# A change to a kernel

A Trainium2 kernel in Tile. Each change is traced through the code before it is run; then its result is given, and at the end why.

## The inputs

From the reference program:

~~~python
D_MODEL = 1024
BATCH = 1
SEQ = 1024
DEPTH = 1
MEM_LEN = 256
EPS = 1e-6
LRU_WIDTH = 512
LRU_BLOCKS = 8
LRU_BLOCK = LRU_WIDTH // LRU_BLOCKS
CONV_WIDTH = 4
LRU_C = 8.0
MLA_HEADS = 8
QK_NOPE = 64
QK_ROPE = 32
QK_HEAD = QK_NOPE + QK_ROPE
V_DIM = 64
Q_LORA = 256
KV_LORA = 128
MLA_WIDTH = MLA_HEADS * V_DIM
ROPE_THETA = 10000.0
Q_BLOCK = 128
MIX_WIDTH = LRU_WIDTH + MLA_WIDTH
OFF_Y = LRU_WIDTH
OFF_CQ = 2 * LRU_WIDTH
OFF_CKV = OFF_CQ + Q_LORA
OFF_KR = OFF_CKV + KV_LORA
IN_COLS = OFF_KR + QK_ROPE
MEM_HEADS = 4
MEM_HEAD_DIM = 128
MEM_WIDTH = MEM_HEADS * MEM_HEAD_DIM
D_FF = 2816
FFN_CONV = 3
kernel_name = "hybrid_rglru_mla_memxattn_convffn_encoder"
~~~

The reference program's inputs, by name, type and shape:

~~~text
x: float32 [1, 1024, 1024]
mem: float32 [1, 256, 1024]
positions: int32 [1, 1024]
attn_norm: float32 [1, 1024]
w_in: float32 [1, 1024, 1440]
lru_conv_w: float32 [1, 2, 4, 512]
lru_conv_b: float32 [1, 2, 512]
lru_w_a: float32 [1, 2, 8, 64, 64]
lru_b_a: float32 [1, 2, 512]
lru_w_i: float32 [1, 2, 8, 64, 64]
lru_b_i: float32 [1, 2, 512]
lru_lambda: float32 [1, 2, 512]
q_a_norm: float32 [1, 256]
w_uq: float32 [1, 256, 768]
kv_a_norm: float32 [1, 128]
w_ukv: float32 [1, 128, 1024]
mla_q_norm: float32 [1, 96]
mla_k_norm: float32 [1, 96]
lru_out_norm: float32 [1, 512]
mla_out_norm: float32 [1, 512]
w_out: float32 [1, 1024, 1024]
mem_attn_norm: float32 [1, 1024]
mem_norm: float32 [1, 1024]
w_mem_q: float32 [1, 1024, 512]
w_mem_kv: float32 [1, 1024, 1024]
mem_q_norm: float32 [1, 128]
mem_k_norm: float32 [1, 128]
w_mem_o: float32 [1, 512, 1024]
ffn_norm: float32 [1, 1024]
w_up: float32 [1, 1024, 5632]
ffn_conv_w: float32 [1, 3, 5632]
ffn_conv_b: float32 [1, 5632]
w_down: float32 [1, 2816, 1024]
~~~

## The kernel

This version passes the check below. Parts that the changes do not touch are left out, as marked.

~~~python
import math
from contextlib import ExitStack
import numpy as np
import concourse.bass as bass
import concourse.tile as tile
from concourse import mybir
from concourse.masks import make_identity
from concourse._compat import with_exitstack
F32 = mybir.dt.float32
F32R = mybir.dt.float32r
I32 = mybir.dt.int32
AF = mybir.ActivationFunctionType
ALU = mybir.AluOpType
AX = mybir.AxisListType
PSUM = bass.MemoryType.PSUM
S = 1024
D = 1024
P = 128
NT = S // P
KD = D // P
LRU = 512
NJ = LRU // P
HEADS = 8
NOPE = 64
ROPE = 32
HALF = ROPE // 2
QKH = NOPE + ROPE
VD = 64
QL = 256
KVL = 128
OFF_CQ = 2 * LRU
LAT = QL + KVL + ROPE
MEM = 256
MH = 4
MHD = 128
MW = MH * MHD
DFF = 2816
NF = DFF // P
EPS = 1e-6
INV_FREQ = [float.fromhex(v) for v in (
# ... lines 41 to 44 left out
def parts(c, bits, n):
    out = []
    for _ in range(n - 1):
        if c == 0.0:
            out.append(0.0)
            continue
        m, e = math.frexp(c)
        h = math.ldexp(round(math.ldexp(m, bits)), e - bits)
        out.append(h)
        c -= h
    out.append(float(np.float32(c)))
    return out
TWO_PI = 2.0 * math.pi
PI_HI = 6.28318530717958647692
TP = parts(PI_HI, 12, 3)
def wrapped(v):
    from decimal import Decimal, getcontext
    getcontext().prec = 60
    tp = Decimal("6.28318530717958647692528676655900576839433879875021164194989")
    r = Decimal(v) % tp
    return float(r - tp if r > tp / 2 else r)
C0 = parts(wrapped(4096), 12, 2)
C1 = parts(wrapped(4096 * 1024), 12, 2)
MAGIC = 12582912.0
@with_exitstack
def trunk_layer(ctx: ExitStack, tc: tile.TileContext, a: dict, out: bass.AP):
    nc = tc.nc
    act, dve, pool, pe = nc.scalar, nc.vector, nc.gpsimd, nc.tensor
    const = ctx.enter_context(tc.tile_pool(name="const", bufs=1))
    big = ctx.enter_context(tc.tile_pool(name="big", bufs=4, side="right", reuse_waits="tile"))
    psA = ExitStack()
    pb2 = psA.enter_context(tc.tile_pool(name="pb2", bufs=2, space=PSUM, reuse_waits="tile"))
    pb1 = psA.enter_context(tc.tile_pool(name="pb1", bufs=4, space=PSUM, reuse_waits="tile"))
    abcd = ExitStack()
    wp = abcd.enter_context(tc.tile_pool(name="wp", bufs=12, reuse_waits="tile"))
    lrs = ExitStack()
    lrup = lrs.enter_context(tc.tile_pool(name="lrup", bufs=1, reuse_waits="tile"))
    ident = const.tile([P, P], F32, name="ident")
    make_identity(nc, ident)
    ones = const.tile([P, 2], F32, name="ones")
    pool.memset(ones, 1.0)
    nhalf = const.tile([P, 16], F32, name="nhalf")
    pool.memset(nhalf, -0.5)
    def f(t):
        return t.bitcast(F32)
    def mm(ps, l, r, start, stop):
        return pe.matmul(ps, lhsT=l, rhs=r, start=start, stop=stop)
    def mm3(ps, lh, ll, rh, rl, start, stop):
        mm(ps, lh, rh, start, False)
        mm(ps, lh, rl, False, False)
        return mm(ps, ll, rh, False, stop)
    def wload(load):
        raw = wp.tile([P, 1024], F32, tag="raw", bufs=2, name="raw")
        load(raw)
        return raw
    def wunit(load, n=1024, gains=None, eng="pool"):
        raw = wload(load)
        return wsplit(raw, n, gains, eng)
    def wsplit(raw, n=1024, gains=None, eng="pool"):
        hi = wp.tile([P, 1024], F32R, tag="w", name="whi")
        lo = wp.tile([P, 1024], F32R, tag="w", name="wlo")
        w = n // len(gains) if gains else n
        for i in range(n // w):
            sl = slice(i * w, (i + 1) * w)
            if eng == "pool":
                if gains:
                    pool.tensor_scalar(raw[:, sl], raw[:, sl], gains[i], 0.0, ALU.mult, ALU.add)
                pool.tensor_scalar(hi[:, sl], raw[:, sl], 1.0, 0.0, ALU.mult, ALU.add)
                pool.tensor_sub(lo[:, sl], raw[:, sl], f(hi)[:, sl])
            elif gains:
                act.activation(hi[:, sl], raw[:, sl], AF.Copy, scale=gains[i])
                dve.scalar_tensor_tensor(lo[:, sl], raw[:, sl], gains[i], f(hi)[:, sl], ALU.mult, ALU.subtract)
            else:
                act.activation(hi[:, sl], raw[:, sl], AF.Copy)
                dve.tensor_sub(lo[:, sl], raw[:, sl], f(hi)[:, sl])
        return hi, lo
    def rsqrt(dst, ss, n):
        pool.tensor_scalar(dst, ss, 1.0 / n, EPS, ALU.mult, ALU.add)
        return pool.tensor_tensor(dst, dst, nhalf[:, :dst.shape[-1]], ALU.pow)
    def pairs(raw, src):
        nc.sync.dma_start(raw.rearrange("p (k c) -> p k c", k=2), src.rearrange("(k p) c -> p k c", p=P))
    w_in = a["w_in"][0]
    def w_in_load(c0):
        def load(raw):
            nc.sync.dma_start(raw.rearrange("p (k c) -> p k c", k=KD),
                              w_in[:, c0:c0 + P].rearrange("(k p) c -> p k c", p=P))
        return wload(load)
    bcs = ExitStack()
    bc = bcs.enter_context(tc.tile_pool(name="bc", bufs=1, reuse_waits="tile"))
    ab = ExitStack()
    tp = ab.enter_context(tc.tile_pool(name="tp", bufs=2, reuse_waits="tile"))
    sm = ab.enter_context(tc.tile_pool(name="sm", bufs=2, reuse_waits="tile"))
    gba = tp.tile([P, D], F32, tag="xr", bufs=2, name="gba")
    xts = []
    for t in range(NT):
        xt = tp.tile([P, D], F32, tag=("xf", "xf", "th0", "th0", "th1", "th1", "th1", "a")[t],
# ... lines 141 to 148 left out
    hT = [[big.tile([P, KD, 512], F32R, tag="big", name=f"hT{h}{s}") for s in range(2)] for h in range(2)]
    scr = lrup.tile([P, NJ, S], F32, tag="lru", name="scr")
    for t in range(NT):
        xt = xts[t]
        ss = sm.tile([P, 1], F32, tag="ss", bufs=4, name="ss")
        act.activation(scr[:, t % 4, :], xt, AF.Square, accum_out=ss)
        rs = sm.tile([P, 1], F32, tag="rs", bufs=4, name="rs")
# ... lines 156 to 162 left out
        for q in range(2):
            ps = pb1.tile([P, 512], F32, tag="b1", name="psx")
# ... lines 165 to 170 left out
    RR = tp.tile([P, 6, P], F32, tag="xr", bufs=2, name="RR")
# ... lines 172 to 175 left out
    def addrows(name, ap, n, w=P):
        r = pos[0]
        rows[name] = r
        pos[0] += n
        nc.sync.dma_start(R1[r:r + n, :w], ap)
# ... lines 181 to 195 left out
    pcols = const.tile([P, P], F32, name="pcols")
    pt = pb1.tile([P, 512], F32, tag="b1", name="ptp")
    pe.transpose(pt[:, :P], R1, ident)
    dve.tensor_copy(pcols, pt[:, :P])
    def col(name, i=0):
        r = rows[name] + i
        return pcols[:, r:r + 1]
    def cols(name, n):
        r = rows[name]
        return pcols[:, r:r + n]
    pool.memset(pcols[NOPE:QKH, rows["q_g"]:rows["q_g"] + 2], 1.0)
    kgs = const.tile([P, 1], F32, name="kgs")
    pool.tensor_scalar(kgs, pcols[:, rows["k_g"]:rows["k_g"] + 1], QKH ** -0.5, 0.0, ALU.mult, ALU.add)
    fcw = const.tile([P, 4 * 44], F32, name="fcw")
# ... lines 210 to 213 left out
    pt = pb1.tile([P, 512], F32, tag="b1", name="ptp2")
# ... lines 215 to 223 left out
    pt = pb1.tile([P, 512], F32, tag="b1", name="ptpos")
    pe.transpose(pt[:, :NT], posf, ident[:NT, :NT])
    posc = const.tile([P, NT], F32, name="posc")
    dve.tensor_copy(posc, pt[:, :NT])
    hb = const.tile([P, 16], F32, name="hb")
    pool.tensor_scalar(hb, cols("b_a", 16), 0.5, 0.0, ALU.mult, ALU.add)
    sp4 = const.tile([P, 16], F32, name="sp4")
# ... lines 231 to 253 left out
    sp2 = const.tile([P, 8], F32, name="sp2")
    pool.tensor_scalar(sp2, sp4[:, :8], 0.5, 0.0, ALU.mult, ALU.add)
    def in_proj(c0):
# ... lines 257 to 260 left out
        ps = pb2.tile([P, S], F32, tag="b2", name="psin")
# ... lines 262 to 268 left out
    lru = lrup.tile([P, NJ, S], F32, tag="lru", name="lru")
    wg = {}
    def gate_unit(jj):
        def load(raw):
            pool.memset(raw, 0.0)
            rv = raw.rearrange("p (j d g c) -> p j d g c", j=2, d=2, g=2)
            for b in range(2):
                for gi, nm in enumerate(("lru_w_a", "lru_w_i")):
                    for d in range(2):
                        nc.sync.dma_start(
                            rv[64 * b:64 * b + 64, :, d, gi, 64 * b:64 * b + 64],
                            a[nm][0, d].rearrange("(j b) p c -> b p j c", b=2)[b][:, 2 * jj:2 * jj + 2, :])
        wg[jj] = wunit(load)
    ssl = const.tile([P, NT], F32, name="ssl")
    ssm = const.tile([P, NT], F32, name="ssm")
    krss = bc.tile([P, NT], F32, name="krss")
    rqC = bc.tile([P, NT, ROPE], F32, name="rqC")
    rqS = bc.tile([P, NT, ROPE], F32, name="rqS")
    krs = bc.tile([P, NT, ROPE], F32, name="krs")
    def group_rs(dst, sq):
        ps = pb1.tile([P, 512], F32, tag="b1", name="pss")
        for t in range(NT):
            pe.matmul(ps[:, 2 * t:2 * t + 2], lhsT=sq[:, t * P:(t + 1) * P], rhs=ones, start=True, stop=True)
        dve.tensor_copy(dst, ps[:, :2 * NT].rearrange("p (t two) -> p t two", two=2)[:, :, 0])
        rsqrt(dst, dst, LRU)
    def xr_stage(j):
        ps = in_proj(j * P)
        xr = tp.tile([P, S + 6], F32, tag="xr", bufs=2, name="xr")
        pool.memset(xr[:, 0:3], 0.0)
        pool.memset(xr[:, S + 3:S + 6], 0.0)
        act.activation(xr[:, 3:S + 3], ps, AF.Copy)
        return xr
    def y_stage(j):
        ps = in_proj(LRU + j * P)
        y = lru[:, j, :]
        act.activation(y, ps, AF.Copy)
        t = tp.tile([P, S], F32, tag="yt", bufs=1, name="yt")
        dve.scalar_tensor_tensor(t, y, 0.044715, y, ALU.mult, ALU.mult)
        dve.scalar_tensor_tensor(t, t, 1.0, y, ALU.add, ALU.mult)
        act.activation(t, t, AF.Tanh, scale=math.sqrt(2.0 / math.pi))
        dve.scalar_tensor_tensor(y, t, 1.0, y, ALU.add, ALU.mult)
    def lru_stage(j, xr):
        hs = []
        for d in range(2):
            i = d * 4 + j
            xf = tp.tile([P, S], F32, tag="xf", name="xf")
# ... lines 315 to 319 left out
            xh = tp.tile([P, S], F32R, tag="th0", name="xh")
            xl = tp.tile([P, S], F32R, tag="th1", bufs=4, name="xl")
# ... lines 322 to 325 left out
            for h in range(2):
                for g in range(2):
                    ps = pb1.tile([P, 512], F32, tag="b1", name="psg")
# ... lines 329 to 332 left out
            thr = tp.tile([P, S], F32, tag="th0", name="thr")
            thi = tp.tile([P, S], F32, tag="th1", bufs=4, name="thi")
# ... lines 335 to 338 left out
            av = tp.tile([P, S], F32, tag="a", name="av")
# ... lines 340 to 349 left out
            else:
                dve.tensor_tensor_scan(h[:, ::-1], av[:, ::-1], thi[:, ::-1], 0.0, ALU.mult, ALU.add)
            hs.append(h)
        pool.tensor_add(hs[0], hs[0], hs[1])
        y = lru[:, j, :]
        dve.scalar_tensor_tensor(y, hs[0], 0.5, y, ALU.mult, ALU.mult)
    wl_ = []
    def lat_units():
        for kk in range(4):
            def load(raw, kk=kk):
                nc.sync.dma_start(raw[:, :2 * LAT].rearrange("p (k c) -> p k c", k=2),
                                  w_in[kk * 2 * P:(kk + 1) * 2 * P, OFF_CQ:OFF_CQ + LAT].rearrange("(k p) c -> p k c", p=P))
            wl_.append(wunit(load, 2 * LAT))
    cns = sm.tile([P, NT, LAT], F32, tag="cns", bufs=1, name="cns")
    def latents(t):
        h, o = t // 4, (t % 4) * P
        ps = pb2.tile([P, S], F32, tag="b2", name="pslat")
        for k in range(KD):
            wh, wl = wl_[k // 2]
            c = (k % 2) * LAT
            mm3(ps[:, :LAT], hT[h][0][:, k, o:o + P], hT[h][1][:, k, o:o + P],
                wh[:, c:c + LAT], wl[:, c:c + LAT], k == 0, k == KD - 1)
        cn = cns[:, t]
        act.activation(cn, ps[:, :LAT], AF.Copy)
        s2 = sm.tile([P, 2], F32, tag="s2", name="s2")
# ... lines 375 to 378 left out
        pool.tensor_tensor(s2, s2, nhalf[:, :2], ALU.pow)
        dve.tensor_scalar(cn[:, :QL], cn[:, :QL], s2[:, 0:1], None, ALU.mult)
        dve.tensor_scalar(cn[:, QL:QL + KVL], cn[:, QL:QL + KVL], s2[:, 1:2], None, ALU.mult)
    def rotated(dst, src, tmp, i, t0, n, nh):
        C = rC[i][:, t0:t0 + n, :].unsqueeze(2).to_broadcast([P, n, nh, ROPE])
        for a_, b_ in ((0, HALF), (HALF, 0)):
            Sb = rS[i][:, t0:t0 + n, a_:a_ + HALF].unsqueeze(2).to_broadcast([P, n, nh, HALF])
            pool.tensor_tensor(tmp[:, :, :, a_:a_ + HALF], src[:, :, :, b_:b_ + HALF], Sb, ALU.mult)
        pool.tensor_tensor(dst, src, C, ALU.mult)
        pool.tensor_add(dst, dst, tmp)
    def rope_tables():
        rtt = tp.tile([P, 8, NT * HALF], F32, tag="yt", bufs=1, name="rtt")
        invf = rtt[:, 7, 64:64 + HALF]
        for i, v in enumerate(INV_FREQ):
            pool.memset(invf[:, i:i + 1], v)
        ang = rtt[:, 6]
# ... lines 395 to 398 left out
        def rint(dst, src, scale):
            dve.tensor_scalar(dst, src, scale, MAGIC, ALU.mult, ALU.add)
            dve.tensor_scalar(dst, dst, -MAGIC, None, ALU.add)
        def reduce2pi(v, tmp):
            rint(tmp, v, 1.0 / TWO_PI)
            for c in TP:
                dve.scalar_tensor_tensor(v, tmp, -c, v, ALU.mult, ALU.add)
# ... lines 406 to 409 left out
        dve.scalar_tensor_tensor(n0, n1, -1024.0, n, ALU.mult, ALU.add)
        dve.tensor_scalar(v1, n1, C1[0], None, ALU.mult)
        dve.tensor_scalar(v0, n0, C0[0], None, ALU.mult)
        for v in (ang, v1, v0):
            reduce2pi(v, tmp)
# ... lines 415 to 420 left out
        dve.tensor_scalar(ang, ang, PI32, -PI32, ALU.min, ALU.max)
        dve.tensor_scalar(v0, ang, -1.0, None, ALU.mult)
        dve.tensor_tensor(v0, v0, ang, ALU.min)
        dve.tensor_scalar(v0, v0, float(np.float32(math.pi / 2)), None, ALU.add)
        act.activation(v1, ang, AF.Sin)
        act.activation(v0, v0, AF.Sin)
        grow = rtt[:, 7, :64].rearrange("p (a b) -> p a b", a=2)
        nc.sync.dma_start(grow[:, 0, :], a["mla_q_norm"][0, NOPE:QKH].partition_broadcast(P))
        nc.sync.dma_start(grow[:, 1, :], a["mla_k_norm"][0, NOPE:QKH].partition_broadcast(P))
        rC, rS = [], []
        for i in range(2):
            if i == 0:
                C, T = rqC, rqS
            else:
                C = krs
                T = sm.tile([P, NT, ROPE], F32, tag="rS", bufs=1, name="rS")
# ... lines 437 to 443 left out
            dve.tensor_mul(T[:, :, HALF:], s3, g1)
            rC.append(C)
            rS.append(T)
        return rC, rS
    xrs = {0: xr_stage(0)}
# ... lines 449 to 466 left out
    for kk in range(2):
        def load(raw, kk=kk):
            nc.sync.dma_start(raw[:, :768], a["w_uq"][0, kk * P:(kk + 1) * P, :])
        wuq.append(wunit(load, 768, [col("qa_g", kk)]))
    wukv = wunit(lambda raw: nc.sync.dma_start(raw, a["w_ukv"][0]), 1024, [col("kva_g")])
    hp = [big.tile([P, 4096], F32, tag="big", name=f"hp{p}") for p in range(4)]
    hq = [t[:, :1536].rearrange("p (t h c) -> p t h c", t=NT, h=2) for t in hp]
    hkv = [t[:, 1536:3584].rearrange("p (t h c) -> p t h c", t=NT, h=2) for t in hp]
    rq, rk, rqk = {}, {}, {}
    half = NT // 2
    def inv_root(r, tmp):
        y, b = tmp
        dve.tensor_scalar(y.bitcast(I32), r.bitcast(I32), 1, None, ALU.logical_shift_right)
        dve.tensor_scalar(y.bitcast(I32), y.bitcast(I32), -1, 0x5f3759df, ALU.mult, ALU.add)
        for k in range(3):
            dve.tensor_tensor(b, r, y, ALU.mult)
            dve.scalar_tensor_tensor(b, b, -0.5, y, ALU.mult, ALU.mult)
            dve.scalar_tensor_tensor(y if k < 2 else r, b, 1.5, y, ALU.add, ALU.mult)
    def head_stats(p, th, tmp):
        if th == 0:
            rqk[p] = bc.tile([P, 2, NT, 2], F32, tag="rqk", bufs=2, name="rqk")
            rq[p], rk[p] = rqk[p][:, 0], rqk[p][:, 1]
        sl = slice(th * half, (th + 1) * half)
        q, kv = hq[p][:, sl], hkv[p][:, sl]
        sk = tmp([P, half, 2, QKH], "sqk")
        act.activation(sk[:, :, :, :NOPE], kv[:, :, :, :NOPE], AF.Square, scale=QKH ** -0.5)
        dve.reduce_sum(rk[p][:, sl], sk[:, :, :, :NOPE], axis=AX.X)
        dve.tensor_tensor(rk[p][:, sl], rk[p][:, sl], krss[:, sl].unsqueeze(2).to_broadcast([P, half, 2]), ALU.add)
        sq = tmp([P, half, 2, QKH], "sqk")
        act.activation(sq, q, AF.Square, scale=QKH ** -0.5)
        dve.reduce_sum(rq[p][:, sl], sq, axis=AX.X)
        dve.tensor_scalar(rq[p][:, sl], rq[p][:, sl], EPS, None, ALU.add)
        qrot = q[:, :, :, NOPE:]
        rotated(qrot, qrot, sq[:, :, :, :ROPE], 0, th * half, half, 2)
    def head_roots(p, th, tmp):
        t32 = tmp([P, 2, 2, half, 2], "t32")
        inv_root(rqk[p][:, :, th * half:(th + 1) * half, :], (t32[:, 0], t32[:, 1]))
    sacc = {}
    def chunks(n=4):
        return [slice(i * S // n, (i + 1) * S // n) for i in range(n)]
    def squares(key, src, first, acc, tmp, last=False):
        if first:
            sacc[key] = acc([P, S], "acc")
            act.activation(sacc[key], src, AF.Square)
        else:
            t = tmp([P, S], "acct")
            act.activation(t, src, AF.Square)
            if last:
                dve.tensor_add(sacc[key], sacc[key], t)
                return
            for c in chunks():
                pool.tensor_add(sacc[key][:, c], sacc[key][:, c], t[:, c])
    def tp_tile(tag, bufs):
        return lambda shape, name: tp.tile(shape, F32, tag=tag, bufs=bufs, name=name)
    mT = [[wp.tile([P, 4, MEM], F32R, tag="w", name="mT") for _ in range(2)]
          for q in range(2)]
    def mem_rows(m):
        mr = tp.tile([P, D], F32, tag="xf", name="mr")
        nc.sync.dma_start(mr, a["mem"][0, m * P:(m + 1) * P, :])
        ss = sm.tile([P, 1], F32, tag="ss", bufs=4, name="ss")
        rs = sm.tile([P, 1], F32, tag="rs", bufs=4, name="rs")
        act.activation(tp.tile([P, D], F32, tag="th1", bufs=4, name="msq"), mr, AF.Square, accum_out=ss)
        rsqrt(rs, ss, D)
        dve.tensor_scalar(mr, mr, rs, None, ALU.mult)
        for q in range(2):
            ps = pb1.tile([P, 512], F32, tag="b1", name="psm")
# ... lines 533 to 539 left out
    for t in range(NT):
        cn = cns[:, t]
        pc = pb1.tile([P, 512], F32, tag="b1", name="psc")
        for i in range(3):
            pe.transpose(pc[:, i * P:(i + 1) * P], cn[:, i * P:(i + 1) * P], ident)
        chl = tp.tile([P, 2, 384], F32R, tag="xr", name="chl")
# ... lines 546 to 548 left out
        pk = pb2.tile([P, 2, 512], F32, tag="b2", name="pk")
# ... lines 550 to 554 left out
        pq = pb2.tile([P, 2, 512], F32, tag="b2", name="pq")
# ... lines 556 to 562 left out
        if t == 0:
            kraw = cns[:, :, QL + KVL:].unsqueeze(2)
            ktmp = tp.tile([P, NT, ROPE], F32, tag="yt", bufs=1, name="ktmp")
# ... lines 566 to 579 left out
    def mem_kv_half(n):
        pkv = [pb1.tile([P, 512], F32, tag="b1", name="pkv") for _ in range(2)]
        for kk in range(4):
            wh, wl = wunit(lambda raw: pairs(raw, a["w_mem_kv"][0, kk * 2 * P:(kk + 1) * 2 * P, n * 512:(n + 1) * 512]),
                           1024, [col("mem_n", 2 * kk), col("mem_n", 2 * kk + 1)], "ad")
            for k2 in range(2):
                k = kk * 2 + k2
                th, tl = mT[k // 4]
                c = k2 * 512
                for m in range(2):
                    with tc.issue_after(last_q.ins):
                        mm3(pkv[m], th[:, k % 4, m * P:(m + 1) * P], tl[:, k % 4, m * P:(m + 1) * P],
                            wh[:, c:c + 512], wl[:, c:c + 512], k == 0, k == KD - 1)
        for m in range(2):
            if n == 0:
                kvr.append(wp.tile([P, 1024], F32, tag="w", name="kvr"))
            act.activation(kvr[m][:, n * 512:(n + 1) * 512], pkv[m], AF.Copy)
    mem_kv_half(0)
    ab.close()
    cs = ExitStack()
    cp = cs.enter_context(tc.tile_pool(name="cp", bufs=2, reuse_waits="tile"))
    mix = {}
    mla_f = {}
    for tag, bufs, n in (("acc", 1, S), ("acct", 1, S), ("mo", 2, S), ("ot", 1, 4 * P), ("vt", 2, S)):
        cp.tile([P, n], F32, tag=tag, bufs=bufs, name=tag)
    def cp_tile(tag):
        return lambda shape, name: cp.tile(shape, F32, tag=tag, bufs=1, name=name)
    later = []
    def to_mix(name, srcs, fast=False):
        m = big.tile([P, 2, 2, S], F32R, tag="big", name=name)
        for i, s in enumerate(srcs):
            if fast:
                act.activation(m[:, 0, i, :], s, AF.Copy)
                dve.tensor_sub(m[:, 1, i, :], s, f(m)[:, 0, i, :])
            else:
                for c in chunks():
                    hi, lo = m[:, 0, i, c], m[:, 1, i, c]
                    later.append(lambda hi=hi, v=s[:, c]: pool.tensor_scalar(hi, v, 1.0, 0.0, ALU.mult, ALU.add))
                    later.append(lambda hi=hi, lo=lo, v=s[:, c]: pool.tensor_sub(lo, v, f(hi)))
        return m
    NQ = HEADS * NT
    vts, kTs, qTs, prs, pTs, pos_ = {}, {}, {}, {}, {}, {}
    def tr96(src, gcol, dst):
        ps = pb1.tile([P, 512], F32, tag="b1", name="ps96")
        for i in range(4):
            pe.transpose(ps[:QKH, i * P:(i + 1) * P], src[:, i, :], ident)
        act.activation(dst[:, 0, :], ps[:QKH, :], AF.Copy, scale=gcol)
        dve.scalar_tensor_tensor(dst[:, 1, :], ps[:QKH, :], gcol, f(dst)[:, 0, :], ALU.mult, ALU.subtract)
    def prep_v(H):
        vt = cp.tile([P, NT, 2, VD], F32R, tag="vt", name="vt")
        v = hkv[H // 2][:, :, H % 2, NOPE:]
        pool.tensor_scalar(vt[:, :, 0, :], v, 1.0, 0.0, ALU.mult, ALU.add)
        for c in (slice(0, half), slice(half, NT)):
            pool.tensor_sub(vt[:, c, 1, :], v[:, c], f(vt)[:, c, 0, :])
        vts[H] = vt
    kns = {}
    def prep_kn(H, th):
        p, hh = H // 2, H % 2
        sl = slice(th * half, (th + 1) * half)
        if th == 0:
            kns[H] = cp.tile([P, NT, QKH], F32, tag="kn", bufs=1, name="kn")
        kn = kns[H][:, sl]
        rb = rk[p][:, sl, hh:hh + 1]
        pool.tensor_tensor(kn[:, :, :NOPE], hkv[p][:, sl, hh, :NOPE], rb.to_broadcast([P, half, NOPE]), ALU.mult)
        pool.tensor_tensor(kn[:, :, NOPE:], krs[:, sl], rb.to_broadcast([P, half, ROPE]), ALU.mult)
    def prep_k(H, n):
        if n == 0:
            kTs[H] = cp.tile([QKH, 2, S], F32R, tag="kT", name="kT")
        tr96(kns[H][:, n * 4:n * 4 + 4], kgs[:QKH], kTs[H][:, :, n * 512:(n + 1) * 512])
    def prep_q(H, n):
        qTs[H, n] = cp.tile([QKH, 2, 512], F32R, tag="qT", name="qT")
        tr96(hq[H // 2][:, n * 4:n * 4 + 4, H % 2, :], col("q_g")[:QKH], qTs[H, n])
    def scores(s):
# ... lines 653 to 655 left out
        psS = pb2.tile([P, S], F32, tag="b2", name="psS")
# ... lines 657 to 659 left out
        st = cp.tile([P, 4], F32, tag="st", bufs=4, name="st")
        dve.tensor_reduce(st[:, 0:1], psS, AX.X, ALU.max, negate=True)
        r = rq[H // 2][:, i, H % 2:H % 2 + 1]
        dve.tensor_scalar(st[:, 1:2], st[:, 0:1], r, None, ALU.mult)
        pr = cp.tile([P, S], F32, tag="pr", bufs=3, name="pr")
        act.activation(pr, psS, AF.Exp, bias=st[:, 1:2], scale=r, accum_out=st[:, 2:3])
# ... lines 666 to 669 left out
    def turn(s):
        qi = s % 2
        if qi == 0:
            pTs[s // 2] = [[wp.tile([P, 4, 2 * P], F32R, tag="w", name="pT") for _ in range(2)] for _ in range(2)]
        pr = prs.pop(s)
        for n in range(2):
            ps = pb1.tile([P, 512], F32, tag="b1", name="psT")
# ... lines 677 to 682 left out
    def values(u, part):
# ... lines 684 to 686 left out
        if part == 0:
            pos_[u] = pb1.tile([P, 512], F32, tag="b1", name="po")
        po = pos_[u][:, :2 * P]
        th, tl = pTs[u][part]
        for k in range(4):
            mm(po, vt[:, part * 4 + k], th[:, k, :], part == 0 and k == 0, False)
            mm(po, vt[:, part * 4 + k], tl[:, k, :], False, part == 1 and k == 3)
        if part == 0:
            return
        if qq == 0 and hh == 0:
            mla_f[p] = cp.tile([P, S], F32, tag="mo", bufs=2, name="mo")
        mo = mla_f[p]
        ot = cp.tile([P, 2, 2 * P], F32, tag="ot", bufs=1, name="ot")[VD * hh:VD * hh + VD]
# ... lines 700 to 722 left out
    for s in range(NQ + 2):
# ... lines 724 to 728 left out
        if s >= 2:
            values((s - 2) // 2, s % 2)
        with tc.issue_after(scaled[min(s + 1, NQ - 1)].ins):
            for fn in later[:2]:
                fn()
        del later[:2]
        if H + 1 < HEADS:
# ... lines 736 to 743 left out
            if i == 3:
                prep_q(H + 1, 0)
            if H % 2 == 0 and H + 2 < HEADS and i in (0, 1):
                head_stats(H // 2 + 1, i, cp_tile("acct"))
                head_roots(H // 2 + 1, i, cp_tile("acct"))
# ... lines 749 to 751 left out
    mkv = lrup.tile([P, 4096], F32R, tag="lru", name="mkv")
    mkT = mkv[:, :2048].rearrange("p (s h m) -> p s h m", s=2, h=MH)
    mv = mkv[:, 2048:].rearrange("p (s m c) -> p s m c", s=2, m=2)
    cs.close()
    bcs.close()
    xps = ExitStack()
    xp = xps.enter_context(tc.tile_pool(name="xp", bufs=NT, side="right", reuse_waits="tile"))
    ds_ = ExitStack()
    dp = ds_.enter_context(tc.tile_pool(name="dp", bufs=1, reuse_waits="tile"))
    x2 = [xp.tile([P, D], F32, tag="x2", name=f"x2_{t}") for t in range(NT)]
    for t in range(NT):
        x2_load = nc.sync.dma_start(x2[t], a["x"][0, t * P:(t + 1) * P, :])
    def mixpart(k):
        m = mix[("lru0", "lru1", "mla0", "mla1")[k // 2]]
        return m[:, 0, k % 2, :], m[:, 1, k % 2, :]
    def w_out_unit(half, kk):
        g = "lru_g" if kk < 2 else "mla_g"
        return wunit(lambda raw: pairs(raw, a["w_out"][0, kk * 2 * P:(kk + 1) * 2 * P, half * 512:(half + 1) * 512]),
                     1024, [col(g, (kk % 2) * 2), col(g, (kk % 2) * 2 + 1)], "ad")
    def out_proj(half, t, wo, groups=(0, 1), wide=False):
        for grp in groups:
            if wide:
                ps = pb2.tile([P, S], F32, tag="b2", name="psPw")[:, :512]
            else:
                ps = pb1.tile([P, 512], F32, tag="b1", name="psP")
            for k in range(4):
                kk = grp * 4 + k
                mh, ml = mixpart(kk)
                wh, wl = wo[kk // 2]
                c = (kk % 2) * 512
                mm3(ps, mh[:, t * P:(t + 1) * P], ml[:, t * P:(t + 1) * P], wh[:, c:c + 512], wl[:, c:c + 512],
                    k == 0, k == 3)
            xs = x2[t][:, half * 512:(half + 1) * 512]
            r = (ssl, ssm)[grp][:, t:t + 1]
            added.append(dve.scalar_tensor_tensor(xs, ps, r, xs, ALU.mult, ALU.add))
    added = []
    last_rs = []
    def normed(src, gb):
        ns = dp.tile([P, 2], F32, tag="nss", bufs=2, name="nss")
        ss, rs = ns[:, 0:1], ns[:, 1:2]
        xs = dp.tile([P, D], F32, tag="xs", bufs=2, name="nxs")
        act.activation(xs, src, AF.Square, accum_out=ss)
        last_rs.append(rsqrt(rs, ss, D))
        if gb is None:
            dve.tensor_scalar(xs, src, rs, None, ALU.mult)
        else:
            dve.scalar_tensor_tensor(xs, src, rs, gb, ALU.mult, ALU.mult)
        return xs
    def turned(xs, dst, o):
        for q in range(2):
            ps = pb1.tile([P, 512], F32, tag="b1", name="psn")
            for k in range(4):
                kk = q * 4 + k
                pe.transpose(ps[:, k * P:(k + 1) * P], xs[:, kk * P:(kk + 1) * P], ident)
            pv = ps.rearrange("p (k c) -> p k c", k=4)
            dh, dl = dst(q)
            dh = dh[:, :, o:o + P]
            act.activation(dh, pv, AF.Copy)
            dve.tensor_sub(dl[:, :, o:o + P], pv, f(dh))
    def headnorm(ps):
        s4 = dp.tile([P, MH], F32, tag="s4", bufs=2, name="s4")
        qn = dp.tile([P, MW], F32, tag="qn", bufs=2, name="qn")
        act.activation(qn, ps, AF.Square)
        dve.reduce_sum(s4, qn.rearrange("p (h c) -> p h c", c=MHD), axis=AX.X)
        rsqrt(s4, s4, MHD)
        dve.tensor_tensor(qn.rearrange("p (h c) -> p h c", c=MHD), ps.rearrange("p (h c) -> p h c", c=MHD),
                          s4.unsqueeze(2).to_broadcast([P, MH, MHD]), ALU.mult)
        return qn
    def headT(qn, g, dh, dl):
        pt = pb1.tile([P, 512], F32, tag="b1", name="pst")
        for h in range(MH):
            pe.transpose(pt[:, h * P:(h + 1) * P], qn[:, h * P:(h + 1) * P], ident)
        pv = pt.rearrange("p (h c) -> p h c", h=MH)
        act.activation(dh, pv, AF.Copy, scale=g)
        dve.scalar_tensor_tensor(dl, pv, g, f(dh), ALU.mult, ALU.subtract)
    wo = [w_out_unit(0, kk) for kk in range(2)]
    for t in range(5):
        out_proj(0, t, wo, (0,), t < 2)
    with tc.issue_after(added[2].ins):
        group_rs(ssm, sacc["mla"])
    with tc.issue_after(x2_load.ins):
        wo += [w_out_unit(0, kk) for kk in range(2, 4)]
    for t in range(5, NT):
        out_proj(0, t, wo, (0,))
        out_proj(0, t - 5, wo, (1,))
    for t in range(NT - 5, NT):
        out_proj(0, t, wo, (1,))
    with tc.issue_after(x2_load.ins):
        wo = [w_out_unit(1, kk) for kk in range(4)]
    kn = []
    with tc.issue_after(added[-6].ins):
        for m in range(2):
            kn.append(headnorm(kvr[m][:, :512]))
            pool.tensor_scalar(mv[:, 0, m, :], kvr[m][:, 512:], 1.0, 0.0, ALU.mult, ALU.add)
            pool.tensor_sub(mv[:, 1, m, :], kvr[m][:, 512:], f(mv)[:, 0, m, :])
    mqg = const.tile([P, 1], F32, name="mqg")
    pool.tensor_scalar(mqg, col("mq_g"), MHD ** -0.5, 0.0, ALU.mult, ALU.add)
    wmq, wmo = [], []
    def wmq_unit(kk):
        wmq.append(wunit(lambda raw: pairs(raw, a["w_mem_q"][0, kk * 2 * P:(kk + 1) * 2 * P, :]), 1024,
                         [col("mema_n", 2 * kk), col("mema_n", 2 * kk + 1)], "ad"))
    def wmo_unit(kk):
        wmo.append(wunit(lambda raw: nc.sync.dma_start(raw, a["w_mem_o"][0, kk * P:(kk + 1) * P, :]), eng="ad"))
    nxs, hT2s, mqs, qTs2, prs2, pTs2, oTs = {}, {}, {}, {}, {}, {}, {}
    def m1a(t):
        nxs[t] = normed(x2[t], None)
    def m1b(t):
        if t % 2 == 0:
            hT2s[t // 2] = big.tile([P, 2, KD, 2 * P], F32R, tag="big", name="hT2")
        hT2, o = hT2s[t // 2], (t % 2) * P
        turned(nxs.pop(t), lambda q: (hT2[:, 0, q * 4:q * 4 + 4], hT2[:, 1, q * 4:q * 4 + 4]), o)
    def m1c(t):
        hT2, o = hT2s[t // 2], (t % 2) * P
        ps = pb1.tile([P, 512], F32, tag="b1", name="psq")
        for k in range(KD):
            wh, wl = wmq[k // 2]
            c = (k % 2) * 512
            mm3(ps, hT2[:, 0, k, o:o + P], hT2[:, 1, k, o:o + P], wh[:, c:c + 512], wl[:, c:c + 512],
                k == 0, k == KD - 1)
        mqs[t] = headnorm(ps)
    def m2a(t):
        qT2 = dp.tile([P, 2, MH, P], F32R, tag="qT2", name="qT2")
        headT(mqs.pop(t), mqg, qT2[:, 0], qT2[:, 1])
        psS = pb2.tile([P, MH, MEM], F32, tag="b2", name="psMS")
        for h in range(MH):
            mm3(psS[:, h, :], qT2[:, 0, h, :], qT2[:, 1, h, :], mkT[:, 0, h, :], mkT[:, 1, h, :], True, True)
        st = dp.tile([P, 3, MH], F32, tag="mst", bufs=2, name="mst")
        dve.tensor_reduce(st[:, 0, :], psS, AX.X, ALU.max, negate=True)
        pr = dp.tile([P, MH, MEM], F32, tag="pr", name="mpr")
# ... lines 881 to 884 left out
        for h in range(MH):
            dve.tensor_scalar(pr[:, h, :], pr[:, h, :], st[:, 2, h:h + 1], None, ALU.mult)
        prs2[t] = pr
    def m2b(t):
        if t % 2 == 0:
            pTs2[t // 2] = big.tile([P, 2, 2, MH, 2 * P], F32R, tag="big", name="mpT")
        pT, o, pr = pTs2[t // 2], (t % 2) * P, prs2.pop(t)
        for m in range(2):
            ps = pb1.tile([P, 512], F32, tag="b1", name="psmT")
            for h in range(MH):
                pe.transpose(ps[:, h * P:(h + 1) * P], pr[:, h, m * P:(m + 1) * P], ident)
            pv = ps.rearrange("p (h c) -> p h c", h=MH)
            dh = pT[:, 0, m, :, o:o + P]
            act.activation(dh, pv, AF.Copy)
            dve.tensor_sub(pT[:, 1, m, :, o:o + P], pv, f(dh))
    def m2c(u):
        pT = pTs2.pop(u)
        oT = dp.tile([P, 2, MH, 2 * P], F32R, tag="oT", bufs=2, name="oT")
        for hb_ in range(2):
            po = pb1.tile([P, 512], F32, tag="b1", name="pmo")
# ... lines 905 to 914 left out
    def memo(t):
        oT, o = oTs[t // 2], (t % 2) * P
        for half in range(2):
            ps = pb1.tile([P, 512], F32, tag="b1", name="psmo")
            for h in range(MH):
                wh, wl = wmo[h]
                mm3(ps, oT[:, 0, h, o:o + P], oT[:, 1, h, o:o + P],
                    wh[:, half * 512:(half + 1) * 512], wl[:, half * 512:(half + 1) * 512], h == 0, h == MH - 1)
            xs = x2[t][:, half * 512:(half + 1) * 512]
            dve.tensor_add(xs, xs, ps)
    h3 = [[None, None], [None, None]]
    def m3(t):
        h = t // 4
        if t % 4 == 0:
            h3[h] = [big.tile([P, KD, 512], F32R, tag="big", name=f"h3{h}{s}") for s in range(2)]
        xs = normed(x2[t], gbf)
        turned(xs, lambda q: (h3[h][0][:, q * 4:q * 4 + 4], h3[h][1][:, q * 4:q * 4 + 4]), (t % 4) * P)
    out_proj(1, 0, wo)
    for m in range(2):
# ... lines 934 to 952 left out
    for t in range(2, NT):
# ... lines 954 to 959 left out
        m2b(t - 2)
        if t >= 4 and t % 2 == 0:
            m2c(t // 2 - 2)
        if t == 4:
# ... lines 964 to 971 left out
    gbf = dp.tile([P, D], F32, tag="qT2", name="gbf")
    nc.sync.dma_start(gbf, a["ffn_norm"][0].partition_broadcast(P))
    memo(1)
    m2c(2)
# ... lines 976 to 990 left out
    m3(7)
    ds_.close()
    dram = ctx.enter_context(tc.tile_pool(name="dram", bufs=1, space=bass.MemoryType.DRAM))
    x2d = dram.tile([NT, P, D], F32, name="x2d")
    actd = dram.tile([NF, P, S], F32, name="actd")
    for t in range(NT):
        nc.sync.dma_start(x2d[t], x2[t])
    xps.close()
    psA.close()
    lrs.close()
    psF = ExitStack()
    pf = psF.enter_context(tc.tile_pool(name="pf", bufs=4, space=PSUM, reuse_waits="tile"))
    fs = ExitStack()
    tps = ExitStack()
    tpl = tps.enter_context(tc.tile_pool(name="tpl", bufs=3, side="right", reuse_waits="tile"))
    fp = fs.enter_context(tc.tile_pool(name="fp", bufs=1, reuse_waits="tile"))
    HK = KD // 2
    PLAIN = 2
    def banks():
        return pf.tile([P, S], F32, tag="bank", name="bank")
    def block(r, c):
        return [h3[c][i][:, r * HK:(r + 1) * HK, :] for i in range(2)]
    B11, B12, B21, B22 = block(0, 0), block(0, 1), block(1, 0), block(1, 1)
    T1 = B12
    def tnew(name):
        t = tpl.tile([P, 2, HK, 512], F32R, tag="T", name=name)
        return [t[:, 0], t[:, 1]]
    T2, T3, T4 = tnew("T2"), tnew("T3"), tnew("T4")
    def tmpf(name, tag=None, dt=F32):
        return fp.tile([P, 512], dt, tag=tag or name, name=name)
    def put(dst, k, v):
        act.activation(dst[0][:, k, :], v, AF.Copy)
        dve.tensor_sub(dst[1][:, k, :], v, f(dst[0])[:, k, :])
    t1s = []
    def combos(k):
        ps = banks()
        for o, x, y in ((0, B12, B11), (512, B22, B12)):
            dst = ps[:, o:o + 512]
            mm(dst, idr[:, 0], x[0][:, k, :], True, False)
            mm(dst, idr[:, 0], x[1][:, k, :], False, False)
            mm(dst, idr[:, 1], y[0][:, k, :], False, False)
            mm(dst, idr[:, 1], y[1][:, k, :], False, True)
        t1 = tmpf("t1", ("p1", "u2", "u3", "th")[k])
        t1s.append(t1)
        act.activation(t1, ps[:, :512], AF.Copy)
        put(T3, k, ps[:, 512:])
        t2 = tmpf("t2", "S1")
        dve.tensor_sub(t2, f(B22[0])[:, k, :], t1)
        dve.tensor_add(t2, t2, f(B22[1])[:, k, :])
        put(T2, k, t2)
        t4 = tmpf("t4", "S2")
        dve.tensor_sub(t4, f(B21[0])[:, k, :], t2)
        dve.tensor_add(t4, t4, f(B21[1])[:, k, :])
        put(T4, k, t4)
    idr = fp.tile([P, 2, P], F32R, name="idr")
    act.activation(idr[:, 0], ident, AF.Copy)
    act.activation(idr[:, 1], ident, AF.Copy, scale=-1.0)
    def up_load(i, s_):
        raw = (wp.tile([P, S], F32, tag="raw", bufs=2, name="rw") if s_ == 0 else
               fp.tile([P, S], F32, tag="rw", bufs=2, name="rw"))
        c0 = s_ * DFF + i * P
        nc.sync.dma_start(raw.rearrange("p (k c) -> p k c", k=KD),
                          a["w_up"][0, :, c0:c0 + P].rearrange("(k p) c -> p k c", p=P))
        return raw
    def conv(i, s_, ps):
        jj = s_ * NF + i
        g = fp.tile([P, S], F32, tag=("g", "u")[s_], name="gu")
        act.activation(g, ps, AF.Identity, bias=fcv[:, 3, jj:jj + 1], scale=fcv[:, 1, jj:jj + 1])
        dve.scalar_tensor_tensor(g[:, 1:], ps[:, :S - 1], fcv[:, 0, jj:jj + 1], g[:, 1:], ALU.mult, ALU.add)
        dve.scalar_tensor_tensor(g[:, :S - 1], ps[:, 1:], fcv[:, 2, jj:jj + 1], g[:, :S - 1], ALU.mult, ALU.add)
        return g
    def gate(i, g, u):
        th = fp.tile([P, S], F32, tag="th", name="th")
        act.activation(th, g, AF.Tanh, scale=0.5)
        dve.scalar_tensor_tensor(g, th, 1.0, g, ALU.add, ALU.mult)
        dve.tensor_mul(th, g, u)
        nc.sync.dma_start(actd[i], th)
    raws = {}
    def prep(i):
        if i >= NF:
            return [], {}
        rg, ru = raws.pop(i)
        A11, A12, A21, A22 = rg[:, :512], rg[:, 512:], ru[:, :512], ru[:, 512:]
        w, S_ = {}, {}
        def split(name, src, eng):
            def go():
                v = src() if callable(src) else src
                o = w[name] = wp.tile([P, 1024], F32R, tag="w", name="wop")
                act.activation(o[:, :512], v, AF.Copy)
                eng.tensor_sub(o[:, 512:], v, f(o)[:, :512])
            return go
        def summed(j, op, x, y):
            def go():
                S_[j] = tmpf(f"S{j}")
                op(S_[j], x() if callable(x) else x, y() if callable(y) else y)
            return go
        steps = [split("11", A11, dve),
                 summed(1, pool.tensor_add, A21, A22), summed(2, pool.tensor_sub, lambda: S_[1], A11),
                 split("2", lambda: S_[2], dve), split("1", lambda: S_[1], pool),
                 summed(3, pool.tensor_sub, A11, A21), split("3", lambda: S_[3], pool),
                 split("12", A12, dve),
                 summed(4, pool.tensor_sub, A12, lambda: S_[2]), split("4", lambda: S_[4], pool),
                 split("22", A22, dve)]
        return steps, w
    def prod(ps, w, b, first):
        for k in range(HK):
            wh, wl = w[:, k * P:(k + 1) * P], w[:, 512 + k * P:512 + (k + 1) * P]
            bh, bl = b[0][:, k, :], b[1][:, k, :]
            pe.matmul(ps, lhsT=wh, rhs=bh, start=first and k == 0, stop=False, skip_group_check=True)
            pe.matmul(ps, lhsT=wh, rhs=bl, start=False, stop=False, skip_group_check=True)
            pe.matmul(ps, lhsT=wl, rhs=bh, start=False, stop=k == HK - 1, skip_group_check=True)
    def run(steps, n):
        for _ in range(min(n, len(steps))):
            steps.pop(0)()
    def load_pair(i):
        if i < NF:
            raws[i] = (up_load(i, 0), up_load(i, 1))
    def up_plain(i, nxt):
        raw = raws.pop(i)
        gu = []
        for s_ in range(2):
            wh, wl = wsplit(raw[s_])
            ps = banks()
            for c in (1, 0):
                for k in range(KD):
                    mm3(ps[:, c * 512:(c + 1) * 512], wh[:, k * P:(k + 1) * P], wl[:, k * P:(k + 1) * P],
                        h3[c][0][:, k, :], h3[c][1][:, k, :], k == 0, k == KD - 1)
            gu.append(conv(i, s_, ps))
            for k in range((2 * i + s_) * HK // (2 * PLAIN), (2 * i + s_ + 1) * HK // (2 * PLAIN)):
                combos(k)
        gate(i, *gu)
    def up_fast(i, w, nxt):
        G, U = banks(), banks()
        a_, c_, b_, d_ = G[:, :512], G[:, 512:], U[:, :512], U[:, 512:]
        p1, u2, u3 = tmpf("p1"), tmpf("u2"), tmpf("u3")
        prod(a_, w["11"], B11, True)
        act.activation(p1, a_, AF.Copy)
        run(nxt, 1)
        prod(b_, w["2"], T2, True)
        dve.tensor_add(u2, b_, p1)
        run(nxt, 2)
        prod(c_, w["1"], T1, True)
        run(nxt, 2)
        prod(b_, w["3"], T3, False)
        dve.tensor_add(u3, b_, p1)
        dve.tensor_add(d_, c_, u3)
        run(nxt, 2)
        prod(a_, w["12"], B21, False)
        run(nxt, 1)
        prod(c_, w["4"], B22, False)
        dve.tensor_add(c_, c_, u2)
        g = conv(i, 0, G)
        run(nxt, 2)
        prod(b_, w["22"], T4, False)
        dve.tensor_add(b_, b_, p1)
        u = conv(i, 1, U)
        run(nxt, len(nxt))
        gate(i, g, u)
    with tc.issue_after(last_rs[-6].ins):
        load_pair(0)
    load_pair(1)
    for i in range(PLAIN):
        up_plain(i, None)
        load_pair(i + 2)
    nxt, w = prep(PLAIN)
    run(nxt, 4)
    for k in range(HK):
        put(T1, k, t1s[k])
    run(nxt, len(nxt))
    for i in range(PLAIN, NF):
        load_pair(i + 2)
        nxt, w2 = prep(i + 1)
        up_fast(i, w, nxt)
        w = w2
    tps.close()
    dn = ExitStack()
    dq = dn.enter_context(tc.tile_pool(name="dq", bufs=3, side="right", reuse_waits="tile"))
    def down_in(s_, k):
        o = k % 2
        ar = tmpf("ar", ("S1", "S2")[o])
        nc.sync.dma_start(ar, actd[k, :, s_ * 512:(s_ + 1) * 512])
        ah, al = tmpf("ah", ("S3", "S4")[o], F32R), tmpf("al", ("u2", "u3")[o], F32R)
        act.activation(ah, ar, AF.Copy)
        dve.tensor_sub(al, ar, f(ah))
        wh, wl = wunit(lambda raw: nc.sync.dma_start(raw, a["w_down"][0, k * P:(k + 1) * P, :]), eng="ad")
        return ah, al, wh, wl
    def down_mm(ps, t, k, ops):
        ah, al, wh, wl = ops
        for half in range(2):
            mm3(ps[:, half * 512:(half + 1) * 512], ah[:, t * P:(t + 1) * P], al[:, t * P:(t + 1) * P],
                wh[:, half * 512:(half + 1) * 512], wl[:, half * 512:(half + 1) * 512], k == 0, k == NF - 1)
    for s_ in range(2):
        pss = [banks() for _ in range(4)]
        ops = [down_in(s_, 0), down_in(s_, 1)]
        for ts in ((0, 1), (2, 3)):
            for k in range(2):
                for t in ts:
                    down_mm(pss[t], t, k, ops[k])
        xr_ = []
        for k in range(2, NF):
            ops = down_in(s_, k)
            for t in range(4):
                down_mm(pss[t], t, k, ops)
            if k >= NF - 5 and len(xr_) < 4:
                xt = dq.tile([P, D], F32, tag="xr", bufs=6, name="xr2")
                nc.sync.dma_start(xt, x2d[s_ * 4 + len(xr_)])
                xr_.append(xt)
        for t in range(4):
            for half in range(2):
                xs = xr_[t][:, half * 512:(half + 1) * 512]
                dve.tensor_add(xs, xs, pss[t][:, half * 512:(half + 1) * 512])
                r0 = (s_ * 4 + t) * P
                nc.sync.dma_start(out[0, r0:r0 + P, half * 512:(half + 1) * 512], xs)
    dn.close()
    fs.close()
    psF.close()
    abcd.close()
_INS = ['x', 'mem', 'positions', 'attn_norm', 'w_in', 'lru_conv_w', 'lru_conv_b', 'lru_w_a', 'lru_b_a',
        'lru_w_i', 'lru_b_i', 'lru_lambda', 'q_a_norm', 'w_uq', 'kv_a_norm', 'w_ukv', 'mla_q_norm',
        'mla_k_norm', 'lru_out_norm', 'mla_out_norm', 'w_out', 'mem_attn_norm', 'mem_norm', 'w_mem_q',
        'w_mem_kv', 'mem_q_norm', 'mem_k_norm', 'w_mem_o', 'ffn_norm', 'w_up', 'ffn_conv_w', 'ffn_conv_b',
        'w_down']
def kernel(**inputs):
    import concourse.bacc as bacc
    from concourse.bass_utils import run_bass_kernel_spmd
    nc = bacc.Bacc("TRN2", target_bir_lowering=False, num_devices=1)
    arrays, args = {}, {}
    for name in _INS:
        arr = np.ascontiguousarray(inputs[name])
        arrays[f"in_{name}"] = arr
        args[name] = nc.dram_tensor(f"in_{name}", arr.shape, mybir.dt.from_np(arr.dtype), kind="ExternalInput").ap()
    out = nc.dram_tensor("out", (1, S, D), F32, kind="ExternalOutput").ap()
    with tile.TileContext(nc, schedule_with_timeline_sim=True) as tc:
        trunk_layer(tc, args, out)
    r = run_bass_kernel_spmd(nc, [arrays], core_ids=[0])
    return r.results[0]["out"]
~~~

## The check

Each version is built for the chip and then run in the instruction-level simulator with its race detector on. The run must end, and the outputs must be finite and agree with the reference within bounds. A version can fail by a data race, a semaphore race, a deadlock, NaN or inf, wrong values, a read of memory that it has not written, or a refusal by the build. The simulator fills memory that was never written with NaN and refuses most reads of bytes that still belong to an earlier tile. Tile gives a tile its slot at its first write; tiles of one tag take their slots in the order in which the code first writes them, while other ready work may be reordered; a deadlock over slots is found when the kernel is built.

## Change 1, to the kernel above

~~~diff
--- before.py
+++ after.py
@@ -1105,11 +1105,10 @@
     def load_pair(i):
         if i < NF:
             raws[i] = (up_load(i, 0), up_load(i, 1))
-    def up_plain(i, nxt):
-        raw = raws.pop(i)
+    def up_plain(i, w):
         gu = []
         for s_ in range(2):
-            wh, wl = wsplit(raw[s_])
+            wh, wl = w[s_]
             ps = banks()
             for c in (1, 0):
                 for k in range(KD):
@@ -1119,12 +1118,14 @@
             for k in range((2 * i + s_) * HK // (2 * PLAIN), (2 * i + s_ + 1) * HK // (2 * PLAIN)):
                 combos(k)
         gate(i, *gu)
-    def up_fast(i, w, nxt):
+    def up_fast(i, w, nxt, last):
         G, U = banks(), banks()
         a_, c_, b_, d_ = G[:, :512], G[:, 512:], U[:, :512], U[:, 512:]
         p1, u2, u3 = tmpf("p1"), tmpf("u2"), tmpf("u3")
         prod(a_, w["11"], B11, True)
         act.activation(p1, a_, AF.Copy)
+        if last is not None:
+            gate(*last)
         run(nxt, 1)
         prod(b_, w["2"], T2, True)
         dve.tensor_add(u2, b_, p1)
@@ -1145,62 +1146,88 @@
         dve.tensor_add(b_, b_, p1)
         u = conv(i, 1, U)
         run(nxt, len(nxt))
-        gate(i, g, u)
-    with tc.issue_after(last_rs[-6].ins):
-        load_pair(0)
-    load_pair(1)
-    for i in range(PLAIN):
-        up_plain(i, None)
-        load_pair(i + 2)
-    nxt, w = prep(PLAIN)
-    run(nxt, 4)
-    for k in range(HK):
-        put(T1, k, t1s[k])
-    run(nxt, len(nxt))
-    for i in range(PLAIN, NF):
-        load_pair(i + 2)
-        nxt, w2 = prep(i + 1)
-        up_fast(i, w, nxt)
-        w = w2
-    tps.close()
-    dn = ExitStack()
-    dq = dn.enter_context(tc.tile_pool(name="dq", bufs=3, side="right", reuse_waits="tile"))
-    def down_in(s_, k):
+        return i, g, u
+    def down_load(s_, k):
+        ar = tmpf("ar", ("S1", "S2")[k % 2])
+        nc.sync.dma_start(ar, actd[k, :, s_ * 512:(s_ + 1) * 512])
+        return ar, wload(lambda raw: nc.sync.dma_start(raw, a["w_down"][0, k * P:(k + 1) * P, :]))
+    def down_split(k, loaded):
+        ar, raw = loaded
         o = k % 2
-        ar = tmpf("ar", ("S1", "S2")[o])
-        nc.sync.dma_start(ar, actd[k, :, s_ * 512:(s_ + 1) * 512])
         ah, al = tmpf("ah", ("S3", "S4")[o], F32R), tmpf("al", ("u2", "u3")[o], F32R)
         act.activation(ah, ar, AF.Copy)
         dve.tensor_sub(al, ar, f(ah))
-        wh, wl = wunit(lambda raw: nc.sync.dma_start(raw, a["w_down"][0, k * P:(k + 1) * P, :]), eng="ad")
-        return ah, al, wh, wl
+        return (ah, al) + tuple(wsplit(raw, eng="ad"))
     def down_mm(ps, t, k, ops):
         ah, al, wh, wl = ops
         for half in range(2):
             mm3(ps[:, half * 512:(half + 1) * 512], ah[:, t * P:(t + 1) * P], al[:, t * P:(t + 1) * P],
                 wh[:, half * 512:(half + 1) * 512], wl[:, half * 512:(half + 1) * 512], k == 0, k == NF - 1)
-    for s_ in range(2):
-        pss = [banks() for _ in range(4)]
-        ops = [down_in(s_, 0), down_in(s_, 1)]
-        for ts in ((0, 1), (2, 3)):
-            for k in range(2):
-                for t in ts:
-                    down_mm(pss[t], t, k, ops[k])
-        xr_ = []
-        for k in range(2, NF):
-            ops = down_in(s_, k)
+    man = ExitStack()
+    with tc.issue_after(last_rs[-6].ins):
+        load_pair(0)
+        w0 = [wsplit(r) for r in raws.pop(0)]
+    man.enter_context(tc.manual_schedule())
+    load_pair(1)
+    load_pair(2)
+    w1 = [wsplit(r) for r in raws.pop(1)]
+    up_plain(0, w0)
+    load_pair(3)
+    nxt, w = prep(PLAIN)
+    run(nxt, 2)
+    up_plain(1, w1)
+    for k in range(HK):
+        put(T1, k, t1s[k])
+    run(nxt, len(nxt))
+    loaded = {}
+    last = None
+    for i in range(PLAIN, NF):
+        nxt, w2 = prep(i + 1)
+        if i == NF - 1:
+            loaded[0] = down_load(0, 0)
+        last = up_fast(i, w, nxt, last)
+        load_pair(i + 2)
+        w = w2
+    gate(*last)
+    tps.close()
+    dn = ExitStack()
+    dq = dn.enter_context(tc.tile_pool(name="dq", bufs=3, side="right", reuse_waits="tile"))
+    order_ = [(s_, k) for s_ in range(2) for k in range(NF)]
+    xr_ = {}
+    def put_out(s_, t):
+        for half in range(2):
+            xs = xr_[s_, t][:, half * 512:(half + 1) * 512]
+            dve.tensor_add(xs, xs, pss[s_][t][:, half * 512:(half + 1) * 512])
+            r0 = (s_ * 4 + t) * P
+            nc.sync.dma_start(out[0, r0:r0 + P, half * 512:(half + 1) * 512], xs)
+    pss = {}
+    loaded[1] = down_load(*order_[1])
+    ready = {0: down_split(0, loaded.pop(0))}
+    for n, (s_, k) in enumerate(order_):
+        if k == 0:
+            pss[s_] = [banks() for _ in range(4)]
+        if n + 1 < len(order_):
+            ready[n + 1] = down_split(order_[n + 1][1], loaded.pop(n + 1))
+        if n + 2 < len(order_):
+            loaded[n + 2] = down_load(*order_[n + 2])
+        if 10 <= k < 14:
+            xt = xr_[s_, k - 10] = dq.tile([P, D], F32, tag="xr", bufs=6, name="xr2")
+            nc.sync.dma_start(xt, x2d[s_ * 4 + k - 10])
+        if k == 1:
+            for t in (0, 1):
+                down_mm(pss[s_][t], t, 1, ready[n])
+            for kk in (0, 1):
+                for t in (2, 3):
+                    down_mm(pss[s_][t], t, kk, ready[n - 1 + kk])
+        else:
+            for t in range(2 if k == 0 else 4):
+                down_mm(pss[s_][t], t, k, ready[n])
+        if k != 0:
+            ready = {m: v for m, v in ready.items() if m > n}
+        if k == NF - 1:
             for t in range(4):
-                down_mm(pss[t], t, k, ops)
-            if k >= NF - 5 and len(xr_) < 4:
-                xt = dq.tile([P, D], F32, tag="xr", bufs=6, name="xr2")
-                nc.sync.dma_start(xt, x2d[s_ * 4 + len(xr_)])
-                xr_.append(xt)
-        for t in range(4):
-            for half in range(2):
-                xs = xr_[t][:, half * 512:(half + 1) * 512]
-                dve.tensor_add(xs, xs, pss[t][:, half * 512:(half + 1) * 512])
-                r0 = (s_ * 4 + t) * P
-                nc.sync.dma_start(out[0, r0:r0 + P, half * 512:(half + 1) * 512], xs)
+                put_out(s_, t)
+    man.close()
     dn.close()
     fs.close()
     psF.close()
~~~

### Trace

1. Hunks in order.
 - `up_plain(i, w)` takes split weights instead of calling `wsplit(raw[s_])` (tag `w`, 12 slots).
 - `up_fast` gains `last`; `gate(*last)` now runs after the `p1` activation, and the function returns `i, g, u` (tags `th`, `g`, `u`, one slot each).
 - `down_in` is divided into `down_load` (tags `S1`/`S2`, `raw`) and `down_split` (`S3`/`S4`, `u2`/`u3`, `w`).
 - Driver: `w0` is split inside the `issue_after` block, then `tc.manual_schedule()` is entered. Loads 1 and 2, `w1`, `up_plain(0)`, load 3, `prep(PLAIN)`, `run(nxt, 2)`, `up_plain(1)`, the `put(T1, ...)` loop and the rest of the steps follow.
 - Fast loop: `load_pair(i + 2)` moves after `up_fast`; `down_load(0, 0)` moves into the last trip.
 - Down loop: one flat list of 44 entries, with split one ahead and load two ahead.

2. Weights of the plain units. `w0` is `[(hi, lo), (hi, lo)]`, and `wh, wl = w[s_]` unpacks it. Four tiles of tag `w` for `w0` and four for `w1` make eight of 12; tile `"11"` of `prep(2)` makes nine. `wsplit` defaults to `eng="pool"`, as it did before, on SBUF operands only, so the Pool engine touches no PSUM. This place closes.

3. Raw slots. Tag `raw` has two slots in `wp`, and tag `rw` has two in `fp`. Load 0 takes the first of each and load 1 the second. Load 2 needs load 0's slots, whose readers are the `w0` splits written earlier. Load 3 needs load 1's slots, whose readers are the `w1` splits, also earlier. For the fast loop, trip i=2 calls `prep(3)`, which finds `raws[3]`; after `up_fast` it loads 4, which `prep(4)` pops in trip 3. At i=21 `prep(22)` returns `[], {}`. Every pop finds its key.

4. The steps run by `run(nxt, 2)`. The list begins `split("11", A11, dve)`, `summed(1, pool.tensor_add, A21, A22)`, `summed(2, pool.tensor_sub, lambda: S_[1], A11)`. Two pops therefore run the first split and `summed(1)`. The latter executes `S_[j] = tmpf(f"S{j}")`, a first write to tag `S1`. Pool `fp` has `bufs=1` and `tmpf` passes no `bufs`, so tag `S1` has exactly one slot. The readers of this `S_[1]` are `summed(2)` and `split("1", lambda: S_[1], pool)`; both remain in `nxt`.

5. What does `up_plain(1, w1)` then write? For i=1, s_=0 the range is `(2*1+0)*4//4 = 2` to `3`, so it calls `combos(2)`; for s_=1 it calls `combos(3)`. Each contains `t2 = tmpf("t2", "S1")` followed by `dve.tensor_sub(t2, f(B22[0])[:, k, :], t1)`, and `t4 = tmpf("t4", "S2")`. So the next first write to tag `S1` after `S_[1]` is `t2` of `combos(2)`, and it needs the only slot, held by `S_[1]`.

6. Can reordering of ready work free that slot? `S_[1]` is released only after `summed(2)` and `split("1")` have read it. `summed(2)` makes the first write of `S_[2]`, tag `S2`, also one slot. In code order the writes of tag `S2` are the `t4` of `combos(0)` to `combos(3)` and then `S_[2]`, because `run(nxt, len(nxt))` comes after `up_plain(1)`. First writes of one tag keep the code's order, so `S_[2]` must follow `t4` of `combos(2)`. That `t4` is formed by `dve.tensor_sub(t4, f(B21[0])[:, k, :], t2)`, which reads `t2` of `combos(2)`, and `t2` waits for `S_[1]`. The ring is: `t2` (slot `S1`) waits for `S_[1]`'s reader `summed(2)`; `summed(2)` (slot `S2`) waits for its turn behind `t4`; `t4` waits for `t2`. No order satisfies it, whether or not `manual_schedule` permits reordering.

7. Did the earlier version have this ring? There `prep(PLAIN)` and `run(nxt, 4)` stood after both `up_plain` calls, so all four `t2` and `t4` preceded `S_[1]` and `S_[2]`. The move of the two steps ahead of `up_plain(1)` creates it.

8. A second place with tag `th`. `combos(3)` takes `t1` with tag `("p1", "u2", "u3", "th")[3]`, which is `th`. Directly after it `gate(1)` writes a new `th` in `act.activation(th, g, AF.Tanh, scale=0.5)`. The reader of the old tile is `put(T1, 3, t1s[3])`, written after `up_plain(1)`, whose first instruction is also on ACT. With free reordering the put may go first. If `tc.manual_schedule()` keeps written order, as its name suggests, ACT would wait behind itself. The Trainium skill's ScalarE queue is strict FIFO (PSUM page, Engine vs sequencer instructions), so nothing would pass it. This is a second ring, dependent on that call's meaning, which no printed line gives.

9. The down loop. At n=1, `down_split(2)` takes tags `S3`, `u2` while `ready[0]` still has `down_mm(..., t, 0, ready[0])` for t=2,3 below it. Those matmuls need only `ready[0]` and `ready[1]`, already split, so the engines themselves form no ring; whether the builder accepts a slot release written after the claim under a manual order is not shown. At n=2 and later, the claimed slots belong to n-1, whose matmuls are already written. `ready` keeps entry 0 until n=1 because of `if k != 0`, and at n=22 and n=23 the same pattern repeats with the keys 22 and 23 present.

10. DRAM and PSUM. `actd[0]` is read by `down_load(0, 0)` long after `gate(0)` stored it, and `actd[21]` is stored by `gate(*last)` before any load of it is written. `pss[1]` needs four banks that `put_out(0, t)` has read before n=22. In `up_fast` the deferred gate reads the previous `g` and `u` before `conv` claims those tags again. These close.

11. Forecast: the slot ring over `S1` and `S2` in steps 4 to 6 holds on every schedule and is found while the kernel is built, before any value is computed. The `th` order of step 8 points to the same kind of failure. A deadlock is expected.

Verdict before the run: it deadlocks (chance of passing: 4 in 100).

### Result

The version deadlocked.

~~~text
DeadlockException: Deadlock detected!
Tile t2_7596 (needed by I-7597, InstTensorTensor from kernel.py::1038) is waiting for a slot of tag 'S1' of pool 'fp' (bufs=1); all of that tag's slots are held by S1_7528.
If the tiles on a line above must be live at the same time, raise bufs= for their tag or give some of them another tag.
  line 1250, in kernel: with tile.TileContext(nc, schedule_with_timeline_sim=True) as tc:
~~~

## Trying a fix

Step 6 already found the fault: `t2_7596` in the message is the `t2` of `combos(2)`, and its only slot of tag `S1` is held by `S1_7528`, written by the second step of `run(nxt, 2)`. A repair must keep `summed(1)` behind `combos(3)`. Steps 8 and 9 show two more claims written before their releases, mended here too.

~~~diff
--- before.py
+++ after.py
@@ -1118,5 +1118,5 @@
             for k in range((2 * i + s_) * HK // (2 * PLAIN), (2 * i + s_ + 1) * HK // (2 * PLAIN)):
                 combos(k)
-        gate(i, *gu)
+        return gu
     def up_fast(i, w, nxt, last):
         G, U = banks(), banks()
@@ -1172,11 +1172,12 @@
     load_pair(2)
     w1 = [wsplit(r) for r in raws.pop(1)]
-    up_plain(0, w0)
+    gate(0, *up_plain(0, w0))
     load_pair(3)
     nxt, w = prep(PLAIN)
-    run(nxt, 2)
-    up_plain(1, w1)
+    run(nxt, 1)
+    gu1 = up_plain(1, w1)
     for k in range(HK):
         put(T1, k, t1s[k])
+    gate(1, *gu1)
     run(nxt, len(nxt))
     loaded = {}
@@ -1207,5 +1208,5 @@
         if k == 0:
             pss[s_] = [banks() for _ in range(4)]
-        if n + 1 < len(order_):
+        if k != 1 and n + 1 < len(order_):
             ready[n + 1] = down_split(order_[n + 1][1], loaded.pop(n + 1))
         if n + 2 < len(order_):
@@ -1220,4 +1221,6 @@
                 for t in (2, 3):
                     down_mm(pss[s_][t], t, kk, ready[n - 1 + kk])
+                if kk == 0:
+                    ready[n + 1] = down_split(order_[n + 1][1], loaded.pop(n + 1))
         else:
             for t in range(2 if k == 0 else 4):
~~~

With one early step only `"11"` is split, the ninth tile of tag `w` out of 12, so `S1` and `S2` stay free for `combos(2)` and `combos(3)`. The `put` loop now precedes the `th` of `gate(1)`, and each third down split follows the last reader of its slots. Every claim then follows its release in code order. The remaining risk is how `manual_schedule` treats pool closings, left-out lines or the weight splits before it. Chance of passing: 82 in 100.

The patched version passed the check.

The run confirms that the patched lines together cure the fault for the check; the patched version was not run on a chip. It gives up the early `summed(1)`. The message reports only the wait for the slot of tag `S1`; it does not name the other two orders. "A repair must keep `summed(1)` behind `combos(3)`" is too strict: the message itself offers a larger `bufs=` or another tag. Neither the `gate(1, *gu1)` move nor the down-loop move is proven necessary. "each third down split" holds only in the sense of the third split of each half: only the splits made at n=1 and n=23 move.

## Why change 1 failed

The rule that decides the case is the stated check: tiles of one tag are first written in code order. It puts `S_[2]` behind the `t4` of `combos(2)` and `combos(3)`; pool `fp` with `bufs=1` leaves no second slot. Before the change, `run(nxt, 4)` stood after both `up_plain` calls, which protected these lines. The build stops while the instructions are being ordered, so nothing reaches a chip.

On a chip. The build stops while the instructions are being ordered, so no program exists and nothing reaches a chip.

The trace in hindsight. The forecast was right: steps 4 to 6 found the reported slot and its holder, and the rest of the ring follows from the code.

Step 9 is false in "At n=2 and later, the claimed slots belong to n-1, whose matmuls are already written". At n=23 the t=2,3 matmuls of `ready[22]` are still to come, as its own last sentence half admits. Step 10's "four banks" is wrong: each `[P, S]` F32 tile is 4 KiB per partition, two banks, so `pss[1]` takes eight.

Step 8 rested on a guess about `tc.manual_schedule()`; its ring was not run alone. It also names `put(T1, 3, t1s[3])` as the reader of the old tile; the `t2` subtraction in `combos(3)` reads it too, and the put is the last reader. The patched version lacks that ring, since `up_plain` returns and the `gate` of unit 1 follows `put(T1, ...)`. The patched version also moves the down split at `k == 1`, so its pass leaves open step 9's doubt about the builder.

To carry over. When preparation steps move ahead of a block, list the tags each step first writes; a tag that the block also writes deadlocks if those steps' tiles hold all of its slots and the holders' remaining readers come only after the block and must themselves wait for something in the block that in turn waits for such a slot, as `summed(2)` does for tag `S2` behind `t4`, which waits for `t2`.
